# A change to a kernel

A Trainium2 kernel in Tile for eight cores. Each change is traced through the code before it is run; then its result is given, and at the end why.

## The inputs

From the reference program:

~~~python
D_MODEL = 1024
BATCH = 1
SEQ = 1024
DEPTH = 1
CONV_CH = D_MODEL
CONV_K = 31
HEAD_DIM = 128
N_HEADS = D_MODEL // HEAD_DIM
DELTA_W = N_HEADS * HEAD_DIM
SHORT_CONV = 5
N_DIR = 2
CHUNK = 64
D_FF = -(-8 * D_MODEL // (3 * 256)) * 256
PLE_DIM = 256
NORM_EPS = 1e-6
LN_EPS = 1e-5
IN_SIZES = (CONV_CH, CONV_CH, DELTA_W, DELTA_W, DELTA_W, DELTA_W,
            N_DIR * N_HEADS, N_DIR * N_HEADS, D_MODEL, D_MODEL)
IN_TOTAL = sum(IN_SIZES)
kernel_name = "hybrid_conformer_gdn_parallel_block"
_drawn_inputs = setup_float32
def setup_float32(seed: int = 0) -> dict:
    key = jax.random.key(0)
    ks = jax.random.split(key, 32)
    f32 = jnp.float32
    def nrm(k, shape, fan_in):
        return jax.random.normal(k, shape, f32) * (fan_in ** -0.5)
    def gain(k, shape):
        return 1.0 + 0.05 * jax.random.normal(k, shape, f32)
    def small(k, shape):
        return 0.01 * jax.random.normal(k, shape, f32)
    a_log = jnp.log(jax.random.uniform(ks[10], (DEPTH, N_DIR, N_HEADS), f32, 1.0, 16.0))
    dt = jnp.exp(jax.random.uniform(ks[11], (DEPTH, N_DIR, N_HEADS), f32,
                                    float(np.log(1e-3)), float(np.log(1e-1))))
    dt_bias = dt + jnp.log(-jnp.expm1(-dt))
    return {
        "x": jax.random.normal(ks[0], (BATCH, SEQ, D_MODEL), f32),
        "p": jax.random.normal(ks[1], (DEPTH, BATCH, SEQ, PLE_DIM), f32),
        "g_mix": gain(ks[2], (DEPTH, D_MODEL)),
        "w_in": nrm(ks[3], (DEPTH, D_MODEL, IN_TOTAL), D_MODEL),
        "conv_dw_w": nrm(ks[4], (DEPTH, CONV_K, CONV_CH), CONV_K),
        "conv_dw_b": small(ks[5], (DEPTH, CONV_CH)),
        "conv_ln_g": gain(ks[6], (DEPTH, CONV_CH)),
        "conv_ln_b": small(ks[7], (DEPTH, CONV_CH)),
        "w_conv_out": nrm(ks[8], (DEPTH, CONV_CH, D_MODEL), CONV_CH),
        "qkv_conv_w": nrm(ks[9], (DEPTH, SHORT_CONV, 3 * DELTA_W), SHORT_CONV),
        "a_log": a_log,
        "dt_bias": dt_bias,
        "delta_norm_g": gain(ks[12], (DEPTH, HEAD_DIM)),
        "w_delta_out": nrm(ks[13], (DEPTH, DELTA_W, D_MODEL), DELTA_W),
        "w_o": nrm(ks[14], (DEPTH, D_MODEL, D_MODEL), D_MODEL),
        "g_ffn": gain(ks[15], (DEPTH, D_MODEL)),
        "w_gate_up": nrm(ks[16], (DEPTH, D_MODEL, 2 * D_FF), D_MODEL),
        "w_down": nrm(ks[17], (DEPTH, D_FF, D_MODEL), D_FF),
        "g_pl": gain(ks[18], (DEPTH, D_MODEL)),
        "w_pl_gate": nrm(ks[19], (DEPTH, D_MODEL, D_MODEL), D_MODEL),
        "w_pl_proj": nrm(ks[20], (DEPTH, PLE_DIM, D_MODEL), PLE_DIM),
        "g_pl_proj": gain(ks[21], (DEPTH, D_MODEL)),
        "g_final": gain(ks[22], (D_MODEL,)),
    }
def setup_float32(seed=0):
    import zlib
    import numpy as np
    out = dict(_drawn_inputs(seed))
    spreads = {}
    factors = {'conv_dw_b': 8.0,
     'conv_ln_g': 2.96,
     'conv_ln_b': 28.544,
     'delta_norm_g': 4.071,
     'g_pl': 25.42,
     'g_pl_proj': 9.307,
     'g_ffn': 2.696}
    for name, (base, spread) in spreads.items():
        noise = np.random.default_rng([zlib.crc32(name.encode()), seed]).standard_normal(out[name].shape)
        drawn = base * np.exp(spread * noise) if base else spread * noise
        out[name] = __import__('jax').numpy.asarray(drawn.astype(out[name].dtype))
    for name, factor in factors.items():
        out[name] = (out[name] * factor).astype(out[name].dtype)
    return out
def setup_inputs():
    return {k: jnp.asarray(v).astype(jnp.bfloat16) for k, v in setup_float32(0).items()}
~~~

## The kernel

This version passes the check below. Parts that the changes do not touch are left out, as marked.

~~~python
from contextlib import ExitStack
from concourse import mybir, bass
from concourse.libnrt import PhysicalAddress, get_dma_mask_from_physical, logical_to_physical_core_id
from concourse.masks import make_identity
BF = mybir.dt.bfloat16
F32 = mybir.dt.float32
I32 = mybir.dt.int32
A = mybir.AluOpType
ACTF = mybir.ActivationFunctionType
R = ("core_a", "core_b", "hbm")
def input_shard_spec():
    return {
        "conv_dw_w": (None, None, R),
        "conv_dw_b": (None, R),
        "a_log": (None, None, R),
        "dt_bias": (None, None, R),
        "p": (None, None, R, None),
    }
KB = 1024
LIVES = {}
def _life(names, size, a, b):
    for n in names.split():
        LIVES[n] = (size, a, b)
_life(" ".join(f"x{i}" for i in range(8)), 2 * KB, 0, 0)
_life("gmixb scr scr2", 2 * KB, 0, 0)
_life("ij ii jj xr", 512, 0, 0)
_life("wlt", KB, 0, 0)
_life("ge", 4 * KB, 0, 0)
_life("lmf", 3584, 0, 0)
_life("tri", KB, 0, 2)
_life("mneg", KB, 0, 3)
_life("lmask", 7 * KB, 0, 4)
_life("ident4", KB, 0, 4)
_life("hT", 16 * KB, 0, 5)
_life("wq wk wv", 2 * KB, 0, 1)
_life("wz wgb wga wsa wsb", 2 * KB, 0, 5)
_life("dconv", 31 * 256, 0, 5)
_life("dsc", 15 * 256, 0, 1)
_life("padq padk padv", 2080, 1, 1)
_life("cpad", 2112, 5, 5)
_life("tb", 2 * KB, 5, 5)
_life("qT kT ktok vtok", 2 * KB, 1, 3)
_life("qtok", 2 * KB, 1, 6)
_life("zs", 2 * KB, 5, 7)
_life("send1", 6 * KB, 5, 5)
_life("send2", 2 * KB, 7, 8)
_life("sqk", 4 * KB, 2, 2)
_life("Ls", 8 * KB, 2, 3)
_life("VK", 8 * KB, 3, 6)
_life("DQ", 4 * KB, 3, 6)
# ... lines 51 to 61 left out
_life("ptok pT", 512, 0, 5)
_life("wpp", 4 * KB, 0, 5)
_life("gpp", 2 * KB, 0, 5)
_life("plr", 4 * KB, 5, 5)
_life("scr3", 4 * KB, 5, 13)
_life("pl", 4 * KB, 5, 12)
_life("xc xsq cn", 2 * KB, 5, 5)
_life("rs", 512, 5, 5)
_life("t1", 4 * KB, 5, 8)
_life("t2", 4 * KB, 8, 8)
_life("yT", 2 * KB, 5, 9)
_life("xown", 2 * KB, 0, 9)
_life("gfin", 2 * KB, 0, 13)
_life("xr2", 4 * KB, 9, 13)
_life("hb hTT", 2 * KB, 9, 12)
_life("hh", 22 * 256, 10, 11)
_life("sg", 1536, 10, 10)
_life("tg", 4 * KB, 12, 12)
_life("ob", 2 * KB, 13, 13)
_life("every", 16 * KB, 13, 13)
_life("selx", 12 * KB, 0, 3)
_life("raw0", 2 * KB, 1, 5)
_life("raw1", 2 * KB, 1, 5)
_life("raw2", 2 * KB, 1, 5)
_life("raw3", 2 * KB, 1, 5)
_life("raw4", 2 * KB, 1, 5)
_life("hT", 16 * KB, 0, 1)
_life("wz", 2 * KB, 0, 1)
_life("wgb", 2 * KB, 0, 1)
_life("wga", 2 * KB, 0, 1)
_life("wsa", 2 * KB, 0, 1)
_life("wsb", 2 * KB, 0, 1)
_life("ij", 512, 1, 1)
_life("ii", 512, 1, 1)
_life("jj", 512, 1, 1)
_life("xr", 512, 1, 1)
_life("wlt", KB, 1, 1)
_life("ge", 4 * KB, 1, 1)
_life("lmf", 3584, 1, 1)
_life("tri", KB, 1, 1)
_life("mneg", KB, 1, 3)
_life("lmask", 7 * KB, 1, 4)
_life("ident4", KB, 1, 4)
_life("selx", 12 * KB, 1, 3)
_life("VK", 8 * KB, 4, 6)
_life("DQ", 8 * KB, 4, 6)
_life("DQ", 4 * KB, 4, 6)
_life("ktok", 2 * KB, 1, 4)
_life("vtok", 2 * KB, 1, 4)
_life("qtok", 2 * KB, 1, 6)
_life("cn", 2 * KB, 8, 8)
_life("t1", 4 * KB, 8, 8)
_life("xc", 2 * KB, 5, 8)
_life("Ls", 64, 2, 2)
_life("dsc", 15 * 256, 0, 1)
del LIVES["Ls"]
_life("hT", 16 * KB, 0, 4)
_life("wz wgb wga wsa wsb", 2 * KB, 0, 4)
_life("dconv", 31 * 256, 1, 7)
_life("dsc", 15 * 256, 0, 1)
_life("raw0 raw1 raw2 raw3 raw4", 2 * KB, 1, 7)
_life("cpad", 2112, 5, 7)
_life("tb", 2 * KB, 5, 7)
_life("send1", 6 * KB, 5, 8)
_life("ptok pT", 512, 0, 7)
_life("wpp", 4 * KB, 0, 7)
_life("gpp", 2 * KB, 0, 7)
_life("plr", 4 * KB, 5, 7)
_life("xsq", 2 * KB, 5, 8)
_life("rs", 512, 5, 8)
WSTART = [2, 2, 2, 2, 3, 5] + [5, 5, 5, 5, 8, 8, 8, 8, 8, 8, 9] + [9, 9, 9, 10, 10, 10] + [10, 10]
WEND = [8] * 4 + [9] * 2 + [10] * 11 + [11] * 6 + [12] * 2
for _i in range(25):
    LIVES[f"w{_i}"] = (8 * KB, WSTART[_i], WEND[_i])
BUDGET = 192 * KB
def _place():
    done, off = [], {}
    for n, (sz, a, b) in sorted(LIVES.items(), key=lambda kv: (-kv[1][0] * (1 + (kv[1][2] - kv[1][1])), kv[0])):
        sz = -(-sz // 64) * 64
        busy = sorted((o, o + s) for o, s, a2, b2 in done if not (b2 < a or b < a2))
        o = 0
        for lo, hi in busy:
            if lo - o >= sz:
                break
            o = max(o, hi)
        assert o + sz <= BUDGET, (n, o + sz)
        done.append((o, sz, a, b))
        off[n] = o
    return off
class ActSets:
    def __init__(self, tc):
        self.tc, self.nc = tc, tc.nc
        self.prev_load = None
        self.cur = []
    def _dep(self, later, earlier):
        self.tc.add_manual_dep(
            later.ins, earlier.ins.name,
            mybir.DependencyInfo(mybir.DependencyClass.NoSync, mybir.DependencyReason.DATA),
            reason="activation table order")
    def switch(self, name):
        ld = self.nc.scalar.preload_act_table_set(name)
        for i in self.cur:
            self._dep(ld, i)
        if self.prev_load is not None and not self.cur:
            self._dep(ld, self.prev_load)
        self.prev_load = ld
        self.cur = []
    def __call__(self, out, in_, func, **kw):
        i = self.nc.scalar.activation(out=out, in_=in_, func=func, **kw)
        if self.prev_load is not None:
            self._dep(i, self.prev_load)
        self.cur.append(i)
        return i
def kernel(tc, ins, outs):
    nc = tc.nc
    G8 = [list(range(8))]
    sp, act, dve, pool_e, pe = nc.sync, nc.scalar, nc.vector, nc.gpsimd, nc.tensor
    pid = nc.sync.partition_id()
    LNEXP, SILU = "natural_log_exp_and_others", "silu_and_others"
    st = ActSets(tc)
# ... lines 182 to 184 left out
    with es:
# ... lines 186 to 189 left out
        def T(name, shape, dt, bufs=1):
            if name in offs:
                return big.tile(shape, dt, name=name, tag=name, bufs=bufs, offset=offs[name])
            return const.tile(shape, dt, name=name, tag=name, bufs=bufs)
        def bank(dt=F32, tag="g", shape=None):
            return ps.tile(shape or [128, 512], dt, tag=tag, bufs={"g": 5, "f": 2, "s": 1}[tag], name=tag)
        xs_in = [T(f"x{i}", [128, 1024], BF) for i in range(8)]
        gmixb = T("gmixb", [128, 1024], BF)
        prm_rows = T("prm_rows", [80, 128], BF)
        dtb = T("dtb", [128, 2], BF)
        alb = T("alb", [128, 2], BF)
        def seg(off, name):
            t = T(name, [128, 8, 128], BF)
            sp.dma_start(out=t[:], in_=wi[:, bass.ds(pid * 128 + off, 128)].rearrange("(k p) c -> p k c", p=128))
            return t
        for i in range(4):
            sp.dma_start(out=xs_in[i][:], in_=x[i * 128:(i + 1) * 128, :])
        act.dma_start(out=gmixb[:], in_=ins["g_mix"][0].partition_broadcast(128))
        act.dma_start(out=prm_rows[0:31, :], in_=ins["conv_dw_w"][0])
        act.dma_start(out=prm_rows[31:32, :], in_=ins["conv_dw_b"][:, :])
        act.dma_start(out=prm_rows[47:48, :], in_=ins["delta_norm_g"][:, :])
        act.dma_start(out=prm_rows[48:56, :], in_=ins["conv_ln_g"][0].rearrange("(k c) -> k c", c=128))
        act.dma_start(out=prm_rows[56:64, :], in_=ins["conv_ln_b"][0].rearrange("(k c) -> k c", c=128))
        act.dma_start(out=prm_rows[64:72, :], in_=ins["g_ffn"][0].rearrange("(k c) -> k c", c=128))
        act.dma_start(out=prm_rows[72:80, :], in_=ins["g_pl"][0].rearrange("(k c) -> k c", c=128))
# ... lines 215 to 221 left out
        sp.dma_start(out=wab[:], in_=wi[:, 6144:6176].rearrange("(k p) c -> p k c", p=128))
        sp.dma_start(out=dtb[:], in_=ins["dt_bias"][0].rearrange("d o -> (d o)").partition_broadcast(128))
        sp.dma_start(out=alb[:], in_=ins["a_log"][0].rearrange("d o -> (d o)").partition_broadcast(128))
        wv = seg(4096, "wv")
        wz = seg(5120, "wz")
        wgb = seg(1024, "wgb")
        wga = seg(0, "wga")
        wsa = seg(6176, "wsa")
        wsb = seg(7200, "wsb")
        ptok = T("ptok", [128, 256], BF)
        sp.dma_start(out=ptok[:], in_=ins["p"][0][0])
        wpp = T("wpp", [128, 2, 1024], BF)
        sp.dma_start(out=wpp[:], in_=ins["w_pl_proj"][0].rearrange("(k p) n -> p k n", p=128))
        gpp = T("gpp", [128, 1024], BF)
        sp.dma_start(out=gpp[:], in_=ins["g_pl_proj"][0].partition_broadcast(128))
        xown = T("xown", [128, 1024], BF)
        sp.dma_start(out=xown[:], in_=x[bass.ds(pid * 128, 128), :])
        gfin = T("gfin", [128, 1024], BF)
        sp.dma_start(out=gfin[:], in_=ins["g_final"][:].partition_broadcast(128))
        W = {}
        def stage(n):
            for i in range(25):
                if WSTART[i] != n:
                    continue
                t = T(f"w{i}", [128, 4096], BF)
                if i < 6 or i >= 23:
                    name = ["w_conv_out", "w_delta_out", "w_o"][i // 2] if i < 6 else "w_pl_gate"
                    hf = i % 2 if i < 6 else i - 23
                    v = t[:].rearrange("p (k n) -> p k n", k=8)
                    sp.dma_start(out=v, in_=ins[name][0][:, hf * 512:(hf + 1) * 512].rearrange("(k p) n -> p k n", p=128))
                elif i < 17:
                    c = i - 6
                    v = t[:].rearrange("p (k g n) -> p k g n", k=8, g=2)
                    for g in range(2):
                        sp.dma_start(out=v[:, :, g, :], in_=ins["w_gate_up"][0][:, g * 2816 + c * 256: g * 2816 + (c + 1) * 256].rearrange("(k p) n -> p k n", p=128))
                else:
                    c = i - 17
                    m = 4 if c < 5 else 2
                    v = t[:].rearrange("p (k n) -> p k n", k=4)
                    sp.dma_start(out=v[:, 0:m, :], in_=ins["w_down"][0][c * 512:c * 512 + m * 128, :].rearrange("(k p) n -> p k n", p=128))
                W[i] = v
        identb = const.tile([128, 128], BF, name="identb")
        make_identity(nc, identb[:])
        onesb = const.tile([128, 128], BF, name="onesb")
        dve.memset(onesb[:], 1.0)
        onesd = const.tile([128, 128], BF, name="onesd")
        dve.memset(onesd[:], 1.0 / 1024.0)
        onesf = const.tile([128, 128], F32, name="onesf")
        dve.memset(onesf[:], 1.0)
        cst = const.tile([128, 4], F32, name="cst")
# ... lines 272 to 274 left out
        dve.memset(cst[:, 3:4], -0.5)
        def rpow(out, in_):
            pool_e.tensor_scalar(out=out, in0=in_, scalar1=1e-6, scalar2=None, op0=A.add)
            pool_e.tensor_tensor(out=out, in0=out, in1=cst[:, 3:4], op=A.pow)
        ms = T("ms", [128, 8], F32)
        rinv = T("rinv", [128, 8], F32)
        hT = T("hT", [128, 8, 1024], BF)
# ... lines 282 to 301 left out
        prm = const.tile([128, 80], F32, name="prm")
        dve.tensor_copy(out=prm[:], in_=pp[:])
        dsc = T("dsc", [128, 15, 128], BF)
        for t in range(15):
            dve.tensor_scalar(out=dsc[:, t, :], in0=identb[:], scalar1=prm[:, 32 + t:33 + t], scalar2=None, op0=A.mult)
        ij = T("ij", [128, 128], I32)
        pool_e.iota(ij[:], pattern=[[-1, 128]], base=0, channel_multiplier=1)
        ii = T("ii", [128, 128], I32)
        pool_e.iota(ii[:], pattern=[[0, 128]], base=0, channel_multiplier=1)
        jj = T("jj", [128, 128], I32)
        pool_e.iota(jj[:], pattern=[[1, 128]], base=0, channel_multiplier=0)
        tri = T("tri", [128, 2, 128], F32)
        dve.tensor_scalar(out=tri[:, 0, :], in0=ij[:], scalar1=0.0, scalar2=None, op0=A.is_le)
        dve.tensor_scalar(out=tri[:, 1, :], in0=ij[:], scalar1=0.0, scalar2=None, op0=A.is_ge)
        NEG = -30000.0
        mneg = T("mneg", [128, 2, 2, 128], BF)
        for d, kind, op in ((0, 0, A.is_ge), (0, 1, A.is_gt), (1, 0, A.is_le), (1, 1, A.is_lt)):
            dve.tensor_scalar(out=mneg[:, d, kind, :], in0=ij[:], scalar1=0.0, scalar2=NEG, op0=op, op1=A.mult)
        ident4 = T("ident4", [128, 4, 128], BF)
# ... lines 321 to 332 left out
        selx = T("selx", [96, 48, 128], BF)
        pool_e.tensor_copy(out=selx[:], in_=sel[:].rearrange("p a b -> p (a b)").unsqueeze(2).broadcast_to([96, 48, 128]))
        stage(1)
        def proj(w, hf, tag="g"):
            o = bank(tag=tag)
            for k in range(8):
                pe.matmul(o[:], w[:, k, :], hT[:, k, hf * 512:(hf + 1) * 512], start=(k == 0), stop=(k == 7))
            return o
# ... lines 341 to 344 left out
        U = T("U", [128, 4, 8], F32)
# ... lines 346 to 351 left out
        AU = T("AU", [128, 4, 8], F32)
# ... lines 353 to 361 left out
        GG = bank(F32, "s", [128, 4, 8])
# ... lines 363 to 365 left out
        GS = T("GS", [128, 4, 8], F32)
# ... lines 367 to 374 left out
        qT = T("qT", [128, 1024], BF)
        kT = T("kT", [128, 1024], BF)
        qtok = T("qtok", [128, 8, 128], BF)
        ktok = T("ktok", [128, 8, 128], BF)
        vtok = T("vtok", [128, 8, 128], BF)
        for hf in range(2):
            dve.tensor_copy(out=pads[0][:, 2 + hf * 512:514 + hf * 512], in_=proj(wq, hf)[:])
            dve.tensor_copy(out=pads[1][:, 2 + hf * 512:514 + hf * 512], in_=proj(wk, hf)[:])
        for s, dst in ((0, qT), (1, kT)):
# ... lines 384 to 388 left out
        for hf in range(2):
            dve.tensor_copy(out=pads[2][:, 2 + hf * 512:514 + hf * 512], in_=proj(wv, hf)[:])
        for hf in range(2):
# ... lines 392 to 397 left out
        for src, dst in ((qT, qtok), (kT, ktok)):
            tp = bank(BF, "g", [128, 8, 128])
            for c in range(8):
                pe.transpose(tp[:, c, :], src[:, c * 128:(c + 1) * 128], identb[:])
            dve.tensor_copy(out=dst[:], in_=tp[:])
        raws = []
        for i, w in enumerate((wz, wgb, wga, wsa, wsb)):
            rt = T(f"raw{i}", [128, 1024], BF)
            for hf in range(2):
                (dve.tensor_copy if i == 2 else act.copy)(out=rt[:, hf * 512:(hf + 1) * 512], in_=proj(w, hf, "f")[:])
            raws.append(rt)
        dconv = T("dconv", [128, 31, 128], BF)
        for t in range(31):
            dve.tensor_scalar(out=dconv[:, t, :], in0=identb[:], scalar1=prm[:, t:t + 1], scalar2=0.5, op0=A.mult, op1=A.mult)
        xr = T("xr", [128, 128], I32)
        dve.tensor_tensor(out=xr[:], in0=ii[:], in1=jj[:], op=A.bitwise_xor)
        lmf = T("lmf", [128, 2, 7, 128], BF)
        lmask = T("lmask", [128, 2, 7, 256], BF)
        wlt = T("wlt", [128, 2, 128], F32)
        ge = T("ge", [128, 2, 8, 128], BF)
# ... lines 418 to 433 left out
        with tc.high_priority(offset=4000):
# ... lines 435 to 442 left out
            XP = T("XPt", [128, 5, 2, 8], F32)
# ... lines 444 to 454 left out
            EX = T("EX", [128, 5, 16], F32)
            st(EX[:].rearrange("p a b -> p (a b)"), XP[:].rearrange("p a b c -> p (a b c)"), ACTF.Exp)
            RC = T("RC", [128, 3, 2, 16], BF)
# ... lines 458 to 463 left out
            RCT = T("RCT", [96, 128], BF)
            dve.tensor_copy(out=RCT[:], in_=rtp[:])
        stage(3)
        with tc.high_priority(offset=4000):
# ... lines 468 to 470 left out
            KQ = T("KQ", [128, 16, 2, 128], BF)
            for g in range(4):
                pool_e.tensor_copy(out=Xg[g][:].rearrange("p a b c -> p (a b) c"), in_=identb[:].unsqueeze(1).broadcast_to([128, 8, 128]))
            for kind in (0, 1):
                for hf in range(2):
# ... lines 476 to 480 left out
                    for d in range(2):
# ... lines 482 to 487 left out
                        E = T("E", [128, 512], BF, bufs=2)
# ... lines 489 to 496 left out
        with tc.high_priority(offset=4000):
            for l in range(7):
                b = 1 << l
                for g in range(4):
# ... lines 501 to 504 left out
                    P = Pb[g][l % 2]
# ... lines 506 to 515 left out
                for g in range(4):
# ... lines 517 to 520 left out
                    P = Pb[g][l % 2]
# ... lines 522 to 533 left out
        with tc.high_priority(offset=4000):
            VK = T("VK", [128, 16, 2, 128], BF)
            DQ = T("DQ", [128, 16, 128], BF)
            for j in range(16):
                c = j % 8
                dve.tensor_scalar(out=VK[:, j, 0, :], in0=vtok[:, c, :], scalar1=EX[:, 4, j:j + 1], scalar2=None, op0=A.mult)
                dve.tensor_scalar(out=VK[:, j, 1, :], in0=ktok[:, c, :], scalar1=EX[:, 0, j:j + 1], scalar2=-1.0, op0=A.mult, op1=A.mult)
                act.activation(out=KQ[:, j, 0, :], in_=ktok[:, c, :], func=ACTF.Copy, scale=EX[:, 2, j:j + 1])
                pool_e.tensor_scalar(out=DQ[:, j, :], in0=identb[:], scalar1=EX[:, 1, j:j + 1], scalar2=None, op0=A.mult)
        stage(5)
        zs = T("zs", [128, 1024], BF)
        cpad = T("cpad", [128, 1054], BF)
        pool_e.memset(cpad[:, 0:15], 0.0)
        pool_e.memset(cpad[:, 1039:1054], 0.0)
        send1 = T("send1", [128, 8, 3, 128], BF)
        send2 = T("send2", [128, 8, 128], BF)
        tb = T("tb", [128, 1024], BF)
        st(tb[:], raws[1][:], ACTF.Tanh, scale=0.5)
        dve.scalar_tensor_tensor(out=cpad[:, 15:1039], in0=tb[:], scalar=1.0, in1=raws[2][:], op0=A.add, op1=A.mult)
        st(zs[:], raws[0][:], ACTF.Silu)
        dve.tensor_scalar(out=zs[:], in0=zs[:], scalar1=prm[:, 47:48], scalar2=None, op0=A.mult)
        for g in (1, 2):
            st(send1[:, :, g, :], raws[2 + g][:].rearrange("p (a b) -> p a b", a=8), ACTF.Tanh, scale=0.5)
        for hf in range(2):
            o = bank(tag="f")
            for t in range(31):
                pe.matmul(o[:], dconv[:, t, :], cpad[:, t + hf * 512:t + hf * 512 + 512], start=(t == 0), stop=(t == 30))
            act.activation(out=send1[:, hf * 4:hf * 4 + 4, 0, :], in_=o[:].rearrange("p (a b) -> p a b", a=4), func=ACTF.Identity, bias=prm[:, 31:32])
        st.switch(LNEXP)
        got1 = T("got1", [128, 8, 3, 128], BF)
        with tc.collective(replica_groups=G8, shared_outs=[got1[:]], sems=1) as cc:
            (r,) = cc.sems
            n = cc.remote_dma_broadcast_einops(got1[:].rearrange("p r a b -> p r (a b)"), send1[:].rearrange("p r a b -> p r (a b)"), remote_sem=r, rearrange="R P S F -> S P R F")
            cc.wait_inc(r, n, acquire=[got1[:]])
        tp = bank(BF, "f", [128, 2, 128])
        for k in range(2):
            pe.transpose(tp[:, k, :], ptok[:, k * 128:(k + 1) * 128], identb[:])
        pT = T("pT", [128, 2, 128], BF)
        act.copy(out=pT[:], in_=tp[:])
        plr = T("plr", [128, 1024], F32)
        pss = T("pss", [128, 2], F32)
        scr3 = T("scr3", [128, 1024], F32)
        for hf in range(2):
# ... lines 577 to 582 left out
        pl = T("pl", [128, 1024], F32)
# ... lines 584 to 588 left out
        xc = T("xc", [128, 8, 128], BF)
        dve.tensor_tensor(out=xc[:], in0=cv, in1=mp[:].unsqueeze(1).broadcast_to([128, 8, 128]), op=A.subtract)
        xsq = T("xsq", [128, 8, 128], BF)
# ... lines 592 to 595 left out
        rs = T("rs", [128, 128], F32)
# ... lines 597 to 600 left out
        with tc.high_priority(offset=4000):
            UW = T("UW", [128, 16, 2, 128], BF)
            AQ = T("AQ", [128, 16, 2, 128], BF)
# ... lines 604 to 621 left out
        with tc.high_priority(offset=4000):
            S = [T(f"S{d}", [128, 8, 128], BF) for d in range(2)]
# ... lines 624 to 636 left out
        with tc.high_priority(offset=4000):
            for hf in range(2):
# ... lines 639 to 655 left out
                st(rr[:], rr[:], ACTF.Exp, scale=-0.5)
                dve.tensor_tensor(out=rr[:], in0=rr[:], in1=zs[:, hf * 512:(hf + 1) * 512], op=A.mult)
                dve.tensor_tensor(out=send2[:, hf * 4:hf * 4 + 4, :], in0=o[:].rearrange("p (a b) -> p a b", a=4), in1=rr[:].rearrange("p (a b) -> p a b", a=4), op=A.mult)
        st.switch(SILU)
        stage(8)
        got2 = T("got2", [128, 8, 128], BF)
# ... lines 662 to 665 left out
        cn = T("cn", [128, 8, 128], BF)
        for k in range(8):
            st(cn[:, k, :], xc[:, k, :], ACTF.Silu, scale=prm[:, 48 + k:49 + k], bias=prm[:, 56 + k:57 + k])
        t1 = T("t1", [128, 8, 128], F32)
        yT = T("yT", [128, 8, 128], BF)
        def chmajor(w, src, hf, tag="g"):
            o = bank(tag=tag)
            for n4 in range(4):
                for k in range(8):
                    pe.matmul(o[:, n4 * 128:(n4 + 1) * 128], W[w[hf]][:, k, n4 * 128:(n4 + 1) * 128], src[:, k, :], start=(n4 == 0 and k == 0), stop=(k == 7), skip_group_check=True)
            return o[:].rearrange("p (a b) -> p a b", a=4)
        for hf in range(2):
            o = chmajor((0, 1), cn, hf, "f")
            dve.scalar_tensor_tensor(out=t1[:, hf * 4:hf * 4 + 4, :], in0=got1[:, hf * 4:hf * 4 + 4, 1, :], scalar=1.0, in1=o, op0=A.add, op1=A.mult)
        for hf in range(2):
            o = chmajor((2, 3), got2, hf)
            t2 = T("t2", [128, 4, 128], F32, bufs=2)
            dve.scalar_tensor_tensor(out=t2[:], in0=got1[:, hf * 4:hf * 4 + 4, 2, :], scalar=1.0, in1=o, op0=A.add, op1=A.mult)
            dve.tensor_tensor(out=yT[:, hf * 4:hf * 4 + 4, :], in0=t1[:, hf * 4:hf * 4 + 4, :], in1=t2[:], op=A.add)
        stage(9)
        xr2 = T("xr2", [128, 1024], F32)
        nst = T("nst", [128, 6], F32)
        def rms_T(src, gcol, dstname, i):
            act.activation(out=scr3[:], in_=src, func=ACTF.Square, scale=1.0 / 32.0, accum_out=nst[:, 2 * i:2 * i + 1])
            rpow(nst[:, 2 * i + 1:2 * i + 2], nst[:, 2 * i:2 * i + 1])
            hb = T("hb", [128, 1024], BF, bufs=1)
            dve.tensor_scalar(out=hb[:], in0=src, scalar1=nst[:, 2 * i + 1:2 * i + 2], scalar2=None, op0=A.mult)
            tp = bank(BF, "g", [128, 8, 128])
            for k in range(8):
                pe.transpose(tp[:, k, :], hb[:, k * 128:(k + 1) * 128], identb[:])
            dst = T("hTT", [128, 8, 128], BF, bufs=1)
            dve.tensor_tensor(out=dst[:], in0=tp[:], in1=prm[:, gcol:gcol + 8].unsqueeze(2).broadcast_to([128, 8, 128]), op=A.mult)
            return dst
        for hf in range(2):
            o = bank()
            for k in range(8):
                pe.matmul(o[:], yT[:, k, :], W[4 + hf][:, k, :], start=(k == 0), stop=(k == 7))
            dve.scalar_tensor_tensor(out=xr2[:, hf * 512:(hf + 1) * 512], in0=o[:], scalar=0.5, in1=xown[:, hf * 512:(hf + 1) * 512], op0=A.mult, op1=A.add)
        h2 = rms_T(xr2[:], 64, "h2", 0)
        stage(10)
        dacc = [bank(), bank()]
        hh = T("hh", [128, 22, 128], BF)
        for c in range(11):
            o = bank()
            ov = o[:].rearrange("p (g a b) -> p g a b", g=2, a=2)
            first = True
            for g in range(2):
                for a in range(2):
                    for k in range(8):
                        pe.matmul(ov[:, g, a], W[6 + c][:, k, g, a * 128:(a + 1) * 128], h2[:, k, :], start=first, stop=(k == 7), skip_group_check=True)
                        first = False
            sg = T("sg", [128, 2, 128], BF, bufs=3)
            st(sg[:], ov[:, 0], ACTF.Silu)
            dve.tensor_tensor(out=hh[:, 2 * c:2 * c + 2, :], in0=ov[:, 1], in1=sg[:], op=A.mult)
        for kk_ in range(22):
            for hf in range(2):
                pe.matmul(dacc[hf][:], hh[:, kk_, :], W[17 + kk_ // 4][:, kk_ % 4, hf * 512:(hf + 1) * 512], start=(kk_ == 0), stop=(kk_ == 21))
        for hf in range(2):
            dve.tensor_tensor(out=xr2[:, hf * 512:(hf + 1) * 512], in0=dacc[hf][:], in1=xr2[:, hf * 512:(hf + 1) * 512], op=A.add)
        h3 = rms_T(xr2[:], 72, "h3", 1)
        dve.tensor_scalar(out=pl[:], in0=pl[:], scalar1=0.5, scalar2=None, op0=A.mult)
        for hf in range(2):
            o = bank()
            for k in range(8):
                pe.matmul(o[:], h3[:, k, :], W[23 + hf][:, k, :], start=(k == 0), stop=(k == 7))
            sl = slice(hf * 512, (hf + 1) * 512)
            tg = T("tg", [128, 512], F32, bufs=2)
            st(tg[:], o[:], ACTF.Tanh, scale=0.5)
            dve.scalar_tensor_tensor(out=tg[:], in0=tg[:], scalar=1.0, in1=pl[:, sl], op0=A.add, op1=A.mult)
            dve.tensor_tensor(out=xr2[:, sl], in0=xr2[:, sl], in1=tg[:], op=A.add)
        act.activation(out=scr3[:], in_=xr2[:], func=ACTF.Square, scale=1.0 / 32.0, accum_out=nst[:, 4:5])
        rpow(nst[:, 5:6], nst[:, 4:5])
        ob = T("ob", [128, 1024], BF)
        dve.scalar_tensor_tensor(out=ob[:], in0=xr2[:], scalar=nst[:, 5:6], in1=gfin[:], op0=A.mult, op1=A.mult)
        every = T("every", [128, 8, 1024], BF)
        with tc.collective(replica_groups=G8, shared_outs=[every[:]], sems=1) as cc:
            (r,) = cc.sems
            for arm in tc.SwitchCoreId([mybir.EngineType.Pool], n=512):
# ... lines 744 to 749 left out
                if me == 0:
                    tot = sum(bin(get_dma_mask_from_physical(p_, phys[0])).count("1") for p_ in phys)
                    cc.wait_inc(r, tot, acquire=[every[:]])
        with tc.If(pid == 0):
            sp.dma_start(out=outs[0][0].rearrange("(r p) f -> p r f", p=128), in_=every[:])
~~~

## The check

Each version is built for the chip and then run in the instruction-level simulator with its race detector on. The run must end, and the outputs must be finite and agree with the reference within bounds. A version can fail by a data race, a semaphore race, a deadlock, NaN or inf, wrong values, a read of memory that it has not written, or a refusal by the build. The simulator fills memory that was never written with NaN and refuses most reads of bytes that still belong to an earlier tile. Tile gives a tile its slot at its first write; tiles of one tag take their slots in the order in which the code first writes them, while other ready work may be reordered; a deadlock over slots is found when the kernel is built. The race detector takes semaphore waits and drains, with what follows from them, as order. Queue order serves between TensorE's matmuls and transposes, except in the row-tile case below; on another engine it does not order a compute instruction's write after an earlier compute instruction's read, whatever the distance. It also counts as data races, when nothing orders them, two engines on one PSUM bank and 32-partition quadrant, reads included; two matmuls from different row tiles of one tiling mode into one bank and quadrant; and two Pool instructions in which different Q7 cores both read or both write the same 16 partitions, the cores being counted from each operand's start partition. A wait on an engine's compute instruction covers its earlier compute instructions. Most reads of SBUF or PSUM bytes last written under another tensor's name are refused, padding included.

## Change 1, to the kernel above

~~~diff
--- before.py
+++ after.py
@@ -1,3 +1,4 @@
+import random
 from contextlib import ExitStack
 from concourse import mybir, bass
 from concourse.libnrt import PhysicalAddress, get_dma_mask_from_physical, logical_to_physical_core_id
@@ -23,31 +24,35 @@
         LIVES[n] = (size, a, b)
 _life(" ".join(f"x{i}" for i in range(8)), 2 * KB, 0, 0)
 _life("gmixb scr scr2", 2 * KB, 0, 0)
-_life("ij ii jj xr", 512, 0, 0)
-_life("wlt", KB, 0, 0)
-_life("ge", 4 * KB, 0, 0)
-_life("lmf", 3584, 0, 0)
-_life("tri", KB, 0, 2)
+_life("ij", 512, 0, 2)
+_life("ii jj xr", 512, 0, 2)
+_life("wlt", KB, 1, 2)
+_life("ge", 4 * KB, 1, 2)
+_life("lmf", 3584, 1, 2)
+_life("tri", KB, 0, 1)
 _life("mneg", KB, 0, 3)
-_life("lmask", 7 * KB, 0, 4)
+_life("lmask", 7 * KB, 1, 4)
 _life("ident4", KB, 0, 4)
-_life("hT", 16 * KB, 0, 5)
+_life("selx", 12 * KB, 0, 3)
+_life("hT", 16 * KB, 0, 4)
 _life("wq wk wv", 2 * KB, 0, 1)
-_life("wz wgb wga wsa wsb", 2 * KB, 0, 5)
-_life("dconv", 31 * 256, 0, 5)
+_life("wz wgb wga wsa wsb", 2 * KB, 0, 4)
+_life("wcv", 2 * KB, 1, 5)
 _life("dsc", 15 * 256, 0, 1)
 _life("padq padk padv", 2080, 1, 1)
-_life("cpad", 2112, 5, 5)
-_life("tb", 2 * KB, 5, 5)
-_life("qT kT ktok vtok", 2 * KB, 1, 3)
+_life("raw0 raw1 raw2 raw3 raw4", 2 * KB, 1, 5)
+_life("cpad", 2112, 4, 5)
+_life("tb", 2 * KB, 4, 5)
+_life("Xc", 8448, 4, 5)
+_life("qT kT", 2 * KB, 1, 3)
+_life("ktok vtok", 2 * KB, 1, 4)
 _life("qtok", 2 * KB, 1, 6)
-_life("zs", 2 * KB, 5, 7)
-_life("send1", 6 * KB, 5, 5)
-_life("send2", 2 * KB, 7, 8)
+_life("zs", 2 * KB, 4, 7)
+_life("send1", 6 * KB, 4, 7)
+_life("send2", 2 * KB, 4, 8)
 _life("sqk", 4 * KB, 2, 2)
-_life("Ls", 8 * KB, 2, 3)
-_life("VK", 8 * KB, 3, 6)
-_life("DQ", 4 * KB, 3, 6)
+_life("VK", 8 * KB, 4, 6)
+_life("DQ", 4 * KB, 4, 6)
 _life("KQ", 8 * KB, 3, 7)
 _life("N0 N1 N2 N3", KB, 3, 4)
 _life("X0 X1 X2 X3", 2 * KB, 3, 6)
@@ -59,95 +64,68 @@
 _life("rr", 4 * KB, 7, 7)
 _life("got1", 6 * KB, 5, 8)
 _life("got2", 2 * KB, 8, 8)
-_life("ptok pT", 512, 0, 5)
-_life("wpp", 4 * KB, 0, 5)
-_life("gpp", 2 * KB, 0, 5)
-_life("plr", 4 * KB, 5, 5)
-_life("scr3", 4 * KB, 5, 13)
-_life("pl", 4 * KB, 5, 12)
-_life("xc xsq cn", 2 * KB, 5, 5)
-_life("rs", 512, 5, 5)
-_life("t1", 4 * KB, 5, 8)
-_life("t2", 4 * KB, 8, 8)
-_life("yT", 2 * KB, 5, 9)
-_life("xown", 2 * KB, 0, 9)
-_life("gfin", 2 * KB, 0, 13)
-_life("xr2", 4 * KB, 9, 13)
-_life("hb hTT", 2 * KB, 9, 12)
-_life("hh", 22 * 256, 10, 11)
-_life("sg", 1536, 10, 10)
-_life("tg", 4 * KB, 12, 12)
-_life("ob", 2 * KB, 13, 13)
-_life("every", 16 * KB, 13, 13)
-_life("selx", 12 * KB, 0, 3)
-_life("raw0", 2 * KB, 1, 5)
-_life("raw1", 2 * KB, 1, 5)
-_life("raw2", 2 * KB, 1, 5)
-_life("raw3", 2 * KB, 1, 5)
-_life("raw4", 2 * KB, 1, 5)
-_life("hT", 16 * KB, 0, 1)
-_life("wz", 2 * KB, 0, 1)
-_life("wgb", 2 * KB, 0, 1)
-_life("wga", 2 * KB, 0, 1)
-_life("wsa", 2 * KB, 0, 1)
-_life("wsb", 2 * KB, 0, 1)
-_life("ij", 512, 1, 1)
-_life("ii", 512, 1, 1)
-_life("jj", 512, 1, 1)
-_life("xr", 512, 1, 1)
-_life("wlt", KB, 1, 1)
-_life("ge", 4 * KB, 1, 1)
-_life("lmf", 3584, 1, 1)
-_life("tri", KB, 1, 1)
-_life("mneg", KB, 1, 3)
-_life("lmask", 7 * KB, 1, 4)
-_life("ident4", KB, 1, 4)
-_life("selx", 12 * KB, 1, 3)
-_life("VK", 8 * KB, 4, 6)
-_life("DQ", 8 * KB, 4, 6)
-_life("DQ", 4 * KB, 4, 6)
-_life("ktok", 2 * KB, 1, 4)
-_life("vtok", 2 * KB, 1, 4)
-_life("qtok", 2 * KB, 1, 6)
-_life("cn", 2 * KB, 8, 8)
-_life("t1", 4 * KB, 8, 8)
-_life("xc", 2 * KB, 5, 8)
-_life("Ls", 64, 2, 2)
-_life("dsc", 15 * 256, 0, 1)
-del LIVES["Ls"]
-_life("hT", 16 * KB, 0, 4)
-_life("wz wgb wga wsa wsb", 2 * KB, 0, 4)
-_life("dconv", 31 * 256, 1, 7)
-_life("dsc", 15 * 256, 0, 1)
-_life("raw0 raw1 raw2 raw3 raw4", 2 * KB, 1, 7)
-_life("cpad", 2112, 5, 7)
-_life("tb", 2 * KB, 5, 7)
-_life("send1", 6 * KB, 5, 8)
 _life("ptok pT", 512, 0, 7)
 _life("wpp", 4 * KB, 0, 7)
 _life("gpp", 2 * KB, 0, 7)
-_life("plr", 4 * KB, 5, 7)
-_life("xsq", 2 * KB, 5, 8)
+_life("plr scr3", 4 * KB, 5, 7)
+_life("pl", 4 * KB, 5, 12)
+_life("xc xsq", 2 * KB, 5, 8)
 _life("rs", 512, 5, 8)
-WSTART = [2, 2, 2, 2, 3, 5] + [5, 5, 5, 5, 8, 8, 8, 8, 8, 8, 9] + [9, 9, 9, 10, 10, 10] + [10, 10]
+_life("cn", 2 * KB, 8, 8)
+_life("t1", 4 * KB, 8, 8)
+_life("t2", 4 * KB, 8, 8)
+_life("yT", 2 * KB, 8, 9)
+_life("xown", 2 * KB, 0, 9)
+_life("gfin", 2 * KB, 0, 12)
+_life("xr2", 4 * KB, 9, 12)
+_life("sqs", 4 * KB, 9, 11)
+_life("identf rdg", 512, 9, 9)
+_life("rB", 512, 10, 10)
+_life("h2", 2 * KB, 9, 10)
+_life("hb", 2 * KB, 9, 11)
+_life("h3", 2 * KB, 11, 12)
+_life("hh", 22 * 256, 10, 11)
+_life("sg", 3 * KB, 10, 10)
+_life("gu", 6 * KB, 10, 10)
+_life("tg", 4 * KB, 12, 13)
+_life("sqf", 2 * KB, 12, 13)
+_life("ob", 2 * KB, 12, 13)
+_life("every", 16 * KB, 13, 13)
 WEND = [8] * 4 + [9] * 2 + [10] * 11 + [11] * 6 + [12] * 2
-for _i in range(25):
-    LIVES[f"w{_i}"] = (8 * KB, WSTART[_i], WEND[_i])
+WSTART = []
 BUDGET = 192 * KB
+LIMIT = 184 * KB
+def _starts():
+    use = [sum(v[0] for v in LIVES.values() if v[1] <= p <= v[2]) for p in range(14)]
+    lo = 2
+    for i in range(25):
+        while lo < WEND[i] and any(use[p] + 8 * KB > LIMIT for p in range(lo, WEND[i] + 1)):
+            lo += 1
+        WSTART.append(lo)
+        for p in range(lo, WEND[i] + 1):
+            use[p] += 8 * KB
+        LIVES[f"w{i}"] = (8 * KB, lo, WEND[i])
+_starts()
 def _place():
-    done, off = [], {}
-    for n, (sz, a, b) in sorted(LIVES.items(), key=lambda kv: (-kv[1][0] * (1 + (kv[1][2] - kv[1][1])), kv[0])):
-        sz = -(-sz // 64) * 64
-        busy = sorted((o, o + s) for o, s, a2, b2 in done if not (b2 < a or b < a2))
-        o = 0
-        for lo, hi in busy:
-            if lo - o >= sz:
-                break
-            o = max(o, hi)
-        assert o + sz <= BUDGET, (n, o + sz)
-        done.append((o, sz, a, b))
-        off[n] = o
-    return off
+    rnd = random.Random(1)
+    for attempt in range(400):
+        key = {n: (v[0] * (1 + v[2] - v[1])) * (1.0 if attempt == 0 else rnd.uniform(0.3, 1.7)) for n, v in LIVES.items()}
+        done, off, top = [], {}, 0
+        for n in sorted(LIVES, key=lambda n: (-key[n], n)):
+            sz, a, b = LIVES[n]
+            sz = -(-sz // 64) * 64
+            busy = sorted((o, o + s) for o, s, a2, b2 in done if not (b2 < a or b < a2))
+            o = 0
+            for lo, hi in busy:
+                if lo - o >= sz:
+                    break
+                o = max(o, hi)
+            done.append((o, sz, a, b))
+            off[n] = o
+            top = max(top, o + sz)
+        if top <= BUDGET:
+            return off
+    raise AssertionError("tiles do not fit")
 class ActSets:
     def __init__(self, tc):
         self.tc, self.nc = tc, tc.nc
@@ -205,7 +183,12 @@
         for i in range(4):
             sp.dma_start(out=xs_in[i][:], in_=x[i * 128:(i + 1) * 128, :])
         act.dma_start(out=gmixb[:], in_=ins["g_mix"][0].partition_broadcast(128))
-        act.dma_start(out=prm_rows[0:31, :], in_=ins["conv_dw_w"][0])
+        tap_rows = T("tap_rows", [32, 128], BF)
+        pool_e.memset(tap_rows[:], 0.0)
+        for j in range(4):
+            for c in range(4):
+                n = 8 if j < 3 else 7
+                act.dma_start(out=tap_rows[c * 8:c * 8 + n, 32 * j:32 * j + 32], in_=ins["conv_dw_w"][0][bass.ds(j, n, step=4), 32 * c:32 * c + 32])
         act.dma_start(out=prm_rows[31:32, :], in_=ins["conv_dw_b"][:, :])
         act.dma_start(out=prm_rows[47:48, :], in_=ins["delta_norm_g"][:, :])
         act.dma_start(out=prm_rows[48:56, :], in_=ins["conv_ln_g"][0].rearrange("(k c) -> k c", c=128))
@@ -239,7 +222,10 @@
         gfin = T("gfin", [128, 1024], BF)
         sp.dma_start(out=gfin[:], in_=ins["g_final"][:].partition_broadcast(128))
         W = {}
-        def stage(n):
+        def gate(i, dep):
+            if dep is not None:
+                tc.add_manual_dep(i.ins, dep.ins.name, mybir.DependencyInfo(mybir.DependencyClass.Sync, mybir.DependencyReason.DATA), reason="load behind an exchange")
+        def stage(n, dep=None):
             for i in range(25):
                 if WSTART[i] != n:
                     continue
@@ -248,17 +234,17 @@
                     name = ["w_conv_out", "w_delta_out", "w_o"][i // 2] if i < 6 else "w_pl_gate"
                     hf = i % 2 if i < 6 else i - 23
                     v = t[:].rearrange("p (k n) -> p k n", k=8)
-                    sp.dma_start(out=v, in_=ins[name][0][:, hf * 512:(hf + 1) * 512].rearrange("(k p) n -> p k n", p=128))
+                    gate(sp.dma_start(out=v, in_=ins[name][0][:, hf * 512:(hf + 1) * 512].rearrange("(k p) n -> p k n", p=128)), dep)
                 elif i < 17:
                     c = i - 6
                     v = t[:].rearrange("p (k g n) -> p k g n", k=8, g=2)
                     for g in range(2):
-                        sp.dma_start(out=v[:, :, g, :], in_=ins["w_gate_up"][0][:, g * 2816 + c * 256: g * 2816 + (c + 1) * 256].rearrange("(k p) n -> p k n", p=128))
+                        gate(sp.dma_start(out=v[:, :, g, :], in_=ins["w_gate_up"][0][:, g * 2816 + c * 256: g * 2816 + (c + 1) * 256].rearrange("(k p) n -> p k n", p=128)), dep)
                 else:
                     c = i - 17
                     m = 4 if c < 5 else 2
                     v = t[:].rearrange("p (k n) -> p k n", k=4)
-                    sp.dma_start(out=v[:, 0:m, :], in_=ins["w_down"][0][c * 512:c * 512 + m * 128, :].rearrange("(k p) n -> p k n", p=128))
+                    gate(sp.dma_start(out=v[:, 0:m, :], in_=ins["w_down"][0][c * 512:c * 512 + m * 128, :].rearrange("(k p) n -> p k n", p=128)), dep)
                 W[i] = v
         identb = const.tile([128, 128], BF, name="identb")
         make_identity(nc, identb[:])
@@ -401,14 +387,21 @@
                 pe.transpose(tp[:, c, :], src[:, c * 128:(c + 1) * 128], identb[:])
             dve.tensor_copy(out=dst[:], in_=tp[:])
         raws = []
-        for i, w in enumerate((wz, wgb, wga, wsa, wsb)):
+        for i, w in enumerate((wgb, wga, wz, wsa, wsb)):
             rt = T(f"raw{i}", [128, 1024], BF)
             for hf in range(2):
-                (dve.tensor_copy if i == 2 else act.copy)(out=rt[:, hf * 512:(hf + 1) * 512], in_=proj(w, hf, "f")[:])
+                act.copy(out=rt[:, hf * 512:(hf + 1) * 512], in_=proj(w, hf, "f")[:])
             raws.append(rt)
-        dconv = T("dconv", [128, 31, 128], BF)
-        for t in range(31):
-            dve.tensor_scalar(out=dconv[:, t, :], in0=identb[:], scalar1=prm[:, t:t + 1], scalar2=0.5, op0=A.mult, op1=A.mult)
+        twp = bank(BF, "s", [128, 32])
+        pe.transpose(twp[:], tap_rows[:], identb[0:32, 0:32])
+        twc = T("twc", [128, 32], BF)
+        dve.tensor_scalar(out=twc[:], in0=twp[:], scalar1=0.5, scalar2=None, op0=A.mult)
+        id32 = T("id32", [128, 32], BF)
+        dve.tensor_tensor(out=id32[:], in0=identb[:, 0:32], in1=identb[:, 32:64], op=A.add)
+        dve.tensor_tensor(out=id32[:], in0=id32[:], in1=identb[:, 64:96], op=A.add)
+        dve.tensor_tensor(out=id32[:], in0=id32[:], in1=identb[:, 96:128], op=A.add)
+        wcv = T("wcv", [128, 32, 32], BF)
+        dve.tensor_tensor(out=wcv[:], in0=id32[:].unsqueeze(1).broadcast_to([128, 32, 32]), in1=twc[:].unsqueeze(2).broadcast_to([128, 32, 32]), op=A.mult)
         xr = T("xr", [128, 128], I32)
         dve.tensor_tensor(out=xr[:], in0=ii[:], in1=jj[:], op=A.bitwise_xor)
         lmf = T("lmf", [128, 2, 7, 128], BF)
@@ -540,26 +533,31 @@
                 dve.tensor_scalar(out=VK[:, j, 1, :], in0=ktok[:, c, :], scalar1=EX[:, 0, j:j + 1], scalar2=-1.0, op0=A.mult, op1=A.mult)
                 act.activation(out=KQ[:, j, 0, :], in_=ktok[:, c, :], func=ACTF.Copy, scale=EX[:, 2, j:j + 1])
                 pool_e.tensor_scalar(out=DQ[:, j, :], in0=identb[:], scalar1=EX[:, 1, j:j + 1], scalar2=None, op0=A.mult)
-        stage(5)
         zs = T("zs", [128, 1024], BF)
-        cpad = T("cpad", [128, 1054], BF)
+        cpad = T("cpad", [128, 1056], BF)
         pool_e.memset(cpad[:, 0:15], 0.0)
-        pool_e.memset(cpad[:, 1039:1054], 0.0)
+        pool_e.memset(cpad[:, 1039:1056], 0.0)
         send1 = T("send1", [128, 8, 3, 128], BF)
         send2 = T("send2", [128, 8, 128], BF)
         tb = T("tb", [128, 1024], BF)
-        st(tb[:], raws[1][:], ACTF.Tanh, scale=0.5)
-        dve.scalar_tensor_tensor(out=cpad[:, 15:1039], in0=tb[:], scalar=1.0, in1=raws[2][:], op0=A.add, op1=A.mult)
-        st(zs[:], raws[0][:], ACTF.Silu)
-        dve.tensor_scalar(out=zs[:], in0=zs[:], scalar1=prm[:, 47:48], scalar2=None, op0=A.mult)
+        st(tb[:], raws[0][:], ACTF.Tanh, scale=0.5)
+        dve.scalar_tensor_tensor(out=cpad[:, 15:1039], in0=tb[:], scalar=1.0, in1=raws[1][:], op0=A.add, op1=A.mult)
+        Xc = T("Xc", [128, 4, 1056], BF)
+        for c in range(4):
+            for j in range(4):
+                e = pool_e if (c + j) % 4 == 3 else dve
+                e.tensor_copy(out=Xc[32 * j:32 * j + 32, c, 0:1052], in_=cpad[32 * c:32 * c + 32, j:j + 1052])
+        for hf in range(2):
+            o = bank(tag="f")
+            for m in range(8):
+                for c in range(4):
+                    pe.matmul(o[32 * c:32 * c + 32, :], wcv[:, c * 8 + m, :], Xc[:, c, 4 * m + hf * 512:4 * m + hf * 512 + 512], start=(m == 0), stop=(m == 7), tile_position=(0, 32 * c))
+            act.activation(out=send1[:, hf * 4:hf * 4 + 4, 0, :], in_=o[:].rearrange("p (a b) -> p a b", a=4), func=ACTF.Identity, bias=prm[:, 31:32])
         for g in (1, 2):
             st(send1[:, :, g, :], raws[2 + g][:].rearrange("p (a b) -> p a b", a=8), ACTF.Tanh, scale=0.5)
-        for hf in range(2):
-            o = bank(tag="f")
-            for t in range(31):
-                pe.matmul(o[:], dconv[:, t, :], cpad[:, t + hf * 512:t + hf * 512 + 512], start=(t == 0), stop=(t == 30))
-            act.activation(out=send1[:, hf * 4:hf * 4 + 4, 0, :], in_=o[:].rearrange("p (a b) -> p a b", a=4), func=ACTF.Identity, bias=prm[:, 31:32])
-        st.switch(LNEXP)
+        st(zs[:], raws[2][:], ACTF.Silu)
+        dve.tensor_scalar(out=zs[:], in0=zs[:], scalar1=prm[:, 47:48], scalar2=None, op0=A.mult)
+        stage(5)
         got1 = T("got1", [128, 8, 3, 128], BF)
         with tc.collective(replica_groups=G8, shared_outs=[got1[:]], sems=1) as cc:
             (r,) = cc.sems
@@ -657,7 +655,6 @@
                 dve.tensor_tensor(out=rr[:], in0=rr[:], in1=zs[:, hf * 512:(hf + 1) * 512], op=A.mult)
                 dve.tensor_tensor(out=send2[:, hf * 4:hf * 4 + 4, :], in0=o[:].rearrange("p (a b) -> p a b", a=4), in1=rr[:].rearrange("p (a b) -> p a b", a=4), op=A.mult)
         st.switch(SILU)
-        stage(8)
         got2 = T("got2", [128, 8, 128], BF)
         with tc.collective(replica_groups=G8, shared_outs=[got2[:]], sems=1) as cc:
             (r,) = cc.sems
@@ -668,43 +665,56 @@
             st(cn[:, k, :], xc[:, k, :], ACTF.Silu, scale=prm[:, 48 + k:49 + k], bias=prm[:, 56 + k:57 + k])
         t1 = T("t1", [128, 8, 128], F32)
         yT = T("yT", [128, 8, 128], BF)
+        first_mm = {}
         def chmajor(w, src, hf, tag="g"):
             o = bank(tag=tag)
             for n4 in range(4):
                 for k in range(8):
-                    pe.matmul(o[:, n4 * 128:(n4 + 1) * 128], W[w[hf]][:, k, n4 * 128:(n4 + 1) * 128], src[:, k, :], start=(n4 == 0 and k == 0), stop=(k == 7), skip_group_check=True)
+                    mm = pe.matmul(o[:, n4 * 128:(n4 + 1) * 128], W[w[hf]][:, k, n4 * 128:(n4 + 1) * 128], src[:, k, :], start=(n4 == 0 and k == 0), stop=(k == 7), skip_group_check=True)
+                    first_mm.setdefault(w[hf], mm)
             return o[:].rearrange("p (a b) -> p a b", a=4)
         for hf in range(2):
             o = chmajor((0, 1), cn, hf, "f")
             dve.scalar_tensor_tensor(out=t1[:, hf * 4:hf * 4 + 4, :], in0=got1[:, hf * 4:hf * 4 + 4, 1, :], scalar=1.0, in1=o, op0=A.add, op1=A.mult)
         for hf in range(2):
             o = chmajor((2, 3), got2, hf)
+            if hf == 0:
+                stage(8, first_mm[2])
             t2 = T("t2", [128, 4, 128], F32, bufs=2)
             dve.scalar_tensor_tensor(out=t2[:], in0=got1[:, hf * 4:hf * 4 + 4, 2, :], scalar=1.0, in1=o, op0=A.add, op1=A.mult)
             dve.tensor_tensor(out=yT[:, hf * 4:hf * 4 + 4, :], in0=t1[:, hf * 4:hf * 4 + 4, :], in1=t2[:], op=A.add)
         stage(9)
+        identf = T("identf", [128, 128], F32)
+        pool_e.tensor_copy(out=identf[:], in_=identb[:])
         xr2 = T("xr2", [128, 1024], F32)
-        nst = T("nst", [128, 6], F32)
-        def rms_T(src, gcol, dstname, i):
-            act.activation(out=scr3[:], in_=src, func=ACTF.Square, scale=1.0 / 32.0, accum_out=nst[:, 2 * i:2 * i + 1])
-            rpow(nst[:, 2 * i + 1:2 * i + 2], nst[:, 2 * i:2 * i + 1])
-            hb = T("hb", [128, 1024], BF, bufs=1)
-            dve.tensor_scalar(out=hb[:], in0=src, scalar1=nst[:, 2 * i + 1:2 * i + 2], scalar2=None, op0=A.mult)
-            tp = bank(BF, "g", [128, 8, 128])
-            for k in range(8):
+        nst = T("nst", [128, 3, 4], F32)
+        H = [slice(0, 512), slice(512, 1024)]
+        def half_T(hf, gcol, dst, i):
+            hb = T("hb", [128, 512], BF, bufs=2)
+            act.copy(out=hb[:], in_=xr2[:, H[hf]])
+            sq = T("sqs", [128, 512], F32, bufs=2)
+            act.activation(out=sq[:], in_=xr2[:, H[hf]], func=ACTF.Square, scale=1.0 / 32.0, accum_out=nst[:, i, hf:hf + 1])
+            tp = bank(BF, "g", [128, 4, 128])
+            for k in range(4):
                 pe.transpose(tp[:, k, :], hb[:, k * 128:(k + 1) * 128], identb[:])
-            dst = T("hTT", [128, 8, 128], BF, bufs=1)
-            dve.tensor_tensor(out=dst[:], in0=tp[:], in1=prm[:, gcol:gcol + 8].unsqueeze(2).broadcast_to([128, 8, 128]), op=A.mult)
-            return dst
+            dve.tensor_tensor(out=dst[:, hf * 4:hf * 4 + 4, :], in0=tp[:], in1=prm[:, gcol + hf * 4:gcol + hf * 4 + 4].unsqueeze(2).broadcast_to([128, 4, 128]), op=A.mult)
+        def rstd(i):
+            pool_e.tensor_scalar(out=nst[:, i, 2:3], in0=nst[:, i, 0:1], scalar1=nst[:, i, 1:2], scalar2=1e-6, op0=A.add, op1=A.add)
+            pool_e.tensor_tensor(out=nst[:, i, 3:4], in0=nst[:, i, 2:3], in1=cst[:, 3:4], op=A.pow)
+            return nst[:, i, 3:4]
+        h2 = T("h2", [128, 8, 128], BF)
         for hf in range(2):
             o = bank()
             for k in range(8):
                 pe.matmul(o[:], yT[:, k, :], W[4 + hf][:, k, :], start=(k == 0), stop=(k == 7))
-            dve.scalar_tensor_tensor(out=xr2[:, hf * 512:(hf + 1) * 512], in0=o[:], scalar=0.5, in1=xown[:, hf * 512:(hf + 1) * 512], op0=A.mult, op1=A.add)
-        h2 = rms_T(xr2[:], 64, "h2", 0)
+            dve.scalar_tensor_tensor(out=xr2[:, H[hf]], in0=o[:], scalar=0.5, in1=xown[:, H[hf]], op0=A.mult, op1=A.add)
+            half_T(hf, 64, h2, 0)
+        r0 = rstd(0)
+        rdg = T("rdg", [128, 128], F32)
+        dve.tensor_scalar(out=rdg[:], in0=identf[:], scalar1=r0, scalar2=None, op0=A.mult)
         stage(10)
-        dacc = [bank(), bank()]
         hh = T("hh", [128, 22, 128], BF)
+        rB = T("rB", [128, 128], F32)
         for c in range(11):
             o = bank()
             ov = o[:].rearrange("p (g a b) -> p g a b", g=2, a=2)
@@ -714,29 +724,45 @@
                     for k in range(8):
                         pe.matmul(ov[:, g, a], W[6 + c][:, k, g, a * 128:(a + 1) * 128], h2[:, k, :], start=first, stop=(k == 7), skip_group_check=True)
                         first = False
-            sg = T("sg", [128, 2, 128], BF, bufs=3)
-            st(sg[:], ov[:, 0], ACTF.Silu)
-            dve.tensor_tensor(out=hh[:, 2 * c:2 * c + 2, :], in0=ov[:, 1], in1=sg[:], op=A.mult)
-        for kk_ in range(22):
-            for hf in range(2):
-                pe.matmul(dacc[hf][:], hh[:, kk_, :], W[17 + kk_ // 4][:, kk_ % 4, hf * 512:(hf + 1) * 512], start=(kk_ == 0), stop=(kk_ == 21))
-        for hf in range(2):
-            dve.tensor_tensor(out=xr2[:, hf * 512:(hf + 1) * 512], in0=dacc[hf][:], in1=xr2[:, hf * 512:(hf + 1) * 512], op=A.add)
-        h3 = rms_T(xr2[:], 72, "h3", 1)
+            if c == 0:
+                rb = bank(F32, "s", [128, 128])
+                pe.matmul(rb[:], onesf[:], rdg[:], start=True, stop=True)
+                act.copy(out=rB[:], in_=rb[:])
+            gu = T("gu", [128, 2, 2, 128], F32, bufs=3)
+            dve.tensor_tensor(out=gu[:].rearrange("p g a b -> p (g a) b"), in0=o[:].rearrange("p (x b) -> p x b", b=128), in1=rB[:].unsqueeze(1).broadcast_to([128, 4, 128]), op=A.mult)
+            sg = T("sg", [128, 2, 128], F32, bufs=3)
+            st(sg[:], gu[:, 0], ACTF.Silu)
+            dve.tensor_tensor(out=hh[:, 2 * c:2 * c + 2, :], in0=gu[:, 1], in1=sg[:], op=A.mult)
+        stage(11)
+        h3 = T("h3", [128, 8, 128], BF)
         dve.tensor_scalar(out=pl[:], in0=pl[:], scalar1=0.5, scalar2=None, op0=A.mult)
+        for hf in range(2):
+            o = bank()
+            for f in range(22):
+                pe.matmul(o[:], hh[:, f, :], W[17 + f // 4][:, f % 4, H[hf]], start=(f == 0), stop=(f == 21))
+            dve.tensor_tensor(out=xr2[:, H[hf]], in0=o[:], in1=xr2[:, H[hf]], op=A.add)
+            half_T(hf, 72, h3, 1)
+            dve.tensor_tensor(out=xr2[:, H[hf]], in0=xr2[:, H[hf]], in1=pl[:, H[hf]], op=A.add)
+        r1 = rstd(1)
+        rh = T("rh", [128, 1], F32)
+        pool_e.tensor_scalar(out=rh[:], in0=r1, scalar1=0.5, scalar2=None, op0=A.mult)
+        ob = T("ob", [128, 1024], BF)
+        tgs = []
         for hf in range(2):
             o = bank()
             for k in range(8):
                 pe.matmul(o[:], h3[:, k, :], W[23 + hf][:, k, :], start=(k == 0), stop=(k == 7))
-            sl = slice(hf * 512, (hf + 1) * 512)
             tg = T("tg", [128, 512], F32, bufs=2)
-            st(tg[:], o[:], ACTF.Tanh, scale=0.5)
-            dve.scalar_tensor_tensor(out=tg[:], in0=tg[:], scalar=1.0, in1=pl[:, sl], op0=A.add, op1=A.mult)
-            dve.tensor_tensor(out=xr2[:, sl], in0=xr2[:, sl], in1=tg[:], op=A.add)
-        act.activation(out=scr3[:], in_=xr2[:], func=ACTF.Square, scale=1.0 / 32.0, accum_out=nst[:, 4:5])
-        rpow(nst[:, 5:6], nst[:, 4:5])
-        ob = T("ob", [128, 1024], BF)
-        dve.scalar_tensor_tensor(out=ob[:], in0=xr2[:], scalar=nst[:, 5:6], in1=gfin[:], op0=A.mult, op1=A.mult)
+            st(tg[:], o[:], ACTF.Tanh, scale=rh[:])
+            dve.tensor_tensor(out=tg[:], in0=tg[:], in1=pl[:, H[hf]], op=A.mult)
+            dve.tensor_tensor(out=tg[:], in0=tg[:], in1=xr2[:, H[hf]], op=A.add)
+            sq = T("sqf", [128, 512], F32, bufs=1)
+            act.activation(out=sq[:], in_=tg[:], func=ACTF.Square, scale=1.0 / 32.0, accum_out=nst[:, 2, hf:hf + 1])
+            dve.tensor_tensor(out=tg[:], in0=tg[:], in1=gfin[:, H[hf]], op=A.mult)
+            tgs.append(tg)
+        r2 = rstd(2)
+        act.activation(out=ob[:, H[0]], in_=tgs[0][:], func=ACTF.Copy, scale=r2)
+        dve.tensor_scalar(out=ob[:, H[1]], in0=tgs[1][:], scalar1=r2, scalar2=None, op0=A.mult)
         every = T("every", [128, 8, 1024], BF)
         with tc.collective(replica_groups=G8, shared_outs=[every[:]], sems=1) as cc:
             (r,) = cc.sems
~~~

### Trace

1. Hunks in order.
- `import random`; the `LIVES` table is rewritten, `_starts()` computes `WSTART`, and `_place()` retries with random keys.
- The DMA into `prm_rows[0:31, :]` is removed. New `tap_rows` [32,128] gets a Pool memset and 16 DMAs.
- `stage` gains `dep`, with a Sync edge.
- `raws` is reordered. `dconv` is replaced by `twp` (PSUM tag "s"), `twc`, `id32` and `wcv`.
- `cpad` grows to 1056 columns. `Xc` is built by 16 shifted copies, and the convolution becomes 64 column-tiled matmuls. `stage(5)` moves later and `st.switch(LNEXP)` goes.
- `stage(8)` moves behind the first matmul on `W[2]`.
- RMS norms are split into halves; `rdg`, `rb` and `rB` carry the first reciprocal. The FFN accumulates one half at a time. The final norm uses two `tg` tiles.

2. Convolution indices. `Xc[32*j+p, c, n] = cpad[32*c+p, j+n]`. For j=0 the source is columns 0..1051; for j=3 it is 3..1054, inside 1056. The matmul reads from `4*m + hf*512`; at m=7, hf=1 that is 540..1051, the last column copied. Bounds hold. Columns 1039..1055 are cleared by the widened memset, so the extra reads are finite.

3. Tap weights. `bass.ds(j, n, step=4)` gives 0,4..28 for j=0; 2,6..30 for j=2; and 3,7..27 (seven rows) for j=3. The 32nd tap is zero in `tap_rows` by its memset. After the transpose, `twc[32*j+p, c*8+m]` is half of tap 4m+j for channel 32c+p. `id32[32*j+p, q]` is 1 where p=q. So the contraction over 128 rows sums four taps for channel 32c+q, and eight m complete the 31. The arithmetic matches the old one.

4. Do four outputs in one bank clobber one another's groups? Outputs are `o[32*c:32*c+32, :]`, one per quadrant, each starting at m=0. The Trainium skill's page "PSUM — Partial Sum Buffer" says that `first_mm` clears the bank only on the quadrants written, and groups in different quadrants are independent. All four use row position 0 and K=128, so there is no pair of row tiles. This closes.

5. Pool copies: (c,j) = (0,3), (1,2), (2,1), (3,0). Every operand starts at a multiple of 32 and spans 32 partitions, so core 0 takes the first 16 and core 1 the next; the four agree among themselves. Full-width Pool neighbours such as `DQ` use core 2 for partitions 32..47. The copies with small j read the memset's bytes in `cpad`, a tracked dependency; (0,3) reads columns 3..14 of it too. A wait on that memset covers Pool work before it. Full-width Pool instructions after the copies lie partly in left-out lines, so this stays an open risk.

6. The removed DMA: who writes `prm_rows[0:31]` now? The old line was `act.dma_start(out=prm_rows[0:31, :], in_=ins["conv_dw_w"][0])`. The remaining printed writes cover row 31, row 47, rows 48..55, 56..63, 64..71 and 72..79. Rows 32..46 are used as `prm[:, 32 + t:33 + t]`, so their load is in left-out lines. No printed line now writes rows 0..30, and the new DMAs write only `tap_rows`.

7. Are those rows still read? `prm = const.tile([128, 80], F32)` is filled by `dve.tensor_copy(out=prm[:], in_=pp[:])`, all 80 columns. The passing version used `prm[:, t:t + 1]` for t=0..30 in `dconv`, so unchanged lines must carry rows 0..30 of `prm_rows` into columns 0..30 of `pp`. The producing line is left out, but it is unaltered and had to read those rows. No clearing was needed before, as every row was loaded. A memset of all 80 rows among the lines after the printed row loads would fight those loads.

8. Consequence. Rows 0..30 × 128 columns are never-written bytes, filled with NaN. If the producer is one transpose of 80 rows through the identity, it reads them at once. Even if the transpose only moves data, the bytes are read. The fact that `prm[:, 0:31]` has no later user does not remove the read.

9. PSUM tag "s": `twp` follows `GG`, whose reader is earlier; `twp` needs only `tap_rows` and `identb`, so no slot cycle appears. `rb` comes later with `act.copy` as reader.

10. `_starts()` may yield any start from 2 up. Printed calls are 1, 3, 5, 8, 9, 10 and 11; a start of 2, 4, 6 or 7 would leave `W[i]` missing unless left-out lines hold its call. The usage total depends on left-out `LIVES` lines and cannot be formed.

11. Removed `st.switch(LNEXP)`: the Exp in the `rr` block now follows a Silu set. The "ScalarE: Activation LUTs" page states that a back-end pass puts a load before each activation that needs one. It need not alter values.

12. Norm algebra. The h2 matmul output is [channel, token]; `rB` is ones times a diagonal, so it holds r0 of each token in every row, which is correct. The gate output is [token, channel] and takes `rh` = 0.5·r1 as a partition scale. `xr2 + pl + tanh·pl` equals the old form. `scr3` has no reader past phase 7.

13. `stage(8, first_mm[2])`: the matmul on `W[2]` needs tiles of earlier stages and `got2`; the later loads wait on it and nothing before it needs them, unless a start of 8 fell on tiles 0..3, which `while lo < WEND[i]` permits only under heavy use.

14. Weighing. The unwritten rows of step 6 are read on every schedule, near the kernel's start, ahead of the Pool risk. The expected failure is a read of never-written memory in `prm_rows`, with NaN as its possible other face.

Verdict before the run: it reads memory that it has not written, or goes out of bounds (chance of passing: 10 in 100).

### Result

The version produced NaN or inf.

~~~text
concourse.bass_interp.WorkerFailure: Worker process crashed during simulation: 1 (exit code 1), 2 (exit code 1), 3 (exit code 1), 4 (exit code 1), 5 (exit code 1), 6 (exit code 1), 7 (exit code 1), 8 (exit code 1)
Worker 1 raised bass_rust.NonfiniteError: s_317 has 3968 nan elements, 38.75%
(The other workers' errors are in this exception's `raised`, and on stderr.)
~~~

## Trying a fix

Steps 6 to 8 found this fault. Rows 0..30 of `prm_rows` hold 31 × 128 = 3968 elements, which is 38.75% of its 80 × 128 = 10240, exactly the count reported for s_317. The repair clears the 31 rows, because their taps now travel through `tap_rows`.

~~~diff
--- before.py
+++ after.py
@@ -186,4 +186,5 @@
         tap_rows = T("tap_rows", [32, 128], BF)
         pool_e.memset(tap_rows[:], 0.0)
+        dve.memset(prm_rows[0:31, :], 0.0)
         for j in range(4):
             for c in range(4):
~~~

The clear gives the 3968 elements a finite value and touches no row that a printed DMA loads, so the read of all 80 rows becomes finite. It adds no tile and no space. The NaN stopped the run early, so later faults may have been hidden. The main one is the Pool copies into `Xc`, whose start partitions 32, 64 and 96 assign other Q7 cores than full-width Pool work does. Chance of passing: 52 in 100.

The patched version passed the check.

The patched version passed, so the unwritten rows were the only fault that the check found; it was not run on a chip. The `dve.memset` quiets the check: by the printed code no remaining user takes columns 0 to 30 of `prm`, so used values stay the same. It gives up no part of the change. The forecast's "all 80 rows" leans on a left-out load of rows 32 to 46.

## Why change 1 failed

The rule that decides the case is the check's own: the simulator fills memory that was never written with NaN, and a version fails by NaN or by a read of memory that it has not written. Before the change the removed load of `conv_dw_w` filled these rows, so the unchanged copy through `pp` into `prm` was safe. The instruction that reads rows 0 to 30 is left out; it is likely the one that fills `pp`.

On a chip the rows would hold leftover bytes that feed only unused columns, as far as the printed code shows, so only the checker objects.

The trace in hindsight. The verdict was right in cause: it named a read of unwritten memory, with NaN as its possible other face, and NaN is how it showed. Steps 6 and 7 decided it, by listing the remaining writers of `prm_rows` and noting that `prm` still copies all 80 columns. Step 8's spread of NaN into columns 31 to 79 was conditional on a left-out producer, and the message does not show it. Steps 7, 8 and 10 rested on left-out lines. The patched version keeps everything else, so for this check it settles the doubts on Pool copies (step 5), missing stages (step 10), the removed `st.switch(LNEXP)` (step 11) and the gated loads (step 13). It has no second fault that the check reports.

To carry over. When a load into part of a packed tile is moved to another tile, check whether an unchanged instruction still reads the whole packed tile, even if the results for those rows have no user left.
